# A change to a kernel

A Trainium2 kernel in raw Bass. Each change is traced through the code before it is run; then its result is given, and at the end why.

## The inputs

From the reference program:

~~~python
D_MODEL = 1024
BATCH = 1
SEQ = 1024
DEPTH = 1
DEC_BATCH = 8
DEC_SEQ = 4
PAST_LEN = 2048
PAGE_SIZE = 128
RW_HEADS = 8
RW_HEAD_DIM = 64
RW_WIDTH = RW_HEADS * RW_HEAD_DIM
DECAY_LORA = 64
A_LORA = 64
GATE_LORA = 128
RW_PROJ = 3 * RW_WIDTH + DECAY_LORA + A_LORA + GATE_LORA
RW_SPLITS = (RW_WIDTH, 2 * RW_WIDTH, 3 * RW_WIDTH, 3 * RW_WIDTH + DECAY_LORA, 3 * RW_WIDTH + DECAY_LORA + A_LORA)
LNX_EPS = 64e-5
MLA_HEADS = 8
QK_NOPE = 64
QK_ROPE = 32
V_DIM = 64
Q_LORA = 384
KV_LORA = 256
MLA_WIDTH = MLA_HEADS * V_DIM
MLA_PROJ = Q_LORA + KV_LORA + QK_ROPE
MLA_SCALE = (QK_NOPE + QK_ROPE) ** -0.5
ROPE_THETA = 10000.0
Q_BLOCK = 128
IN_PROJ = MLA_PROJ + RW_PROJ
MIX_WIDTH = RW_WIDTH + MLA_WIDTH
N_MEM = 256
MEM_HEADS = 4
MEM_HEAD_DIM = D_MODEL // MEM_HEADS
MEM_SCALE = MEM_HEAD_DIM ** -0.5
D_FF = 2816
CONV_W = 3
NORM_EPS = 1e-6
kernel_name = 'hymba_rwkv7_mla_memory_convffn_step'
~~~

The reference program's inputs, by name, type and shape:

~~~text
x_prompt: float32 [1, 1024, 1024]
x_sample: float32 [8, 4, 1024]
cache_mla_latent: float32 [1, 160, 128, 256]
cache_mla_krope: float32 [1, 160, 128, 32]
cache_mem_k: float32 [1, 8, 256, 4, 256]
cache_mem_v: float32 [1, 8, 256, 4, 256]
state_rwkv: float32 [1, 8, 8, 64, 64]
state_rwkv_shift: float32 [1, 8, 1792]
state_ffn_conv: float32 [1, 8, 2, 5632]
page_table: int32 [8, 16]
mem_prompt: float32 [1, 256, 1024]
g_mix: float32 [1, 1024]
w_in: float32 [1, 1024, 2464]
q_norm_g: float32 [1, 384]
kv_norm_g: float32 [1, 256]
w_uq: float32 [1, 384, 768]
w_ukv: float32 [1, 256, 1024]
g_mla_out: float32 [1, 512]
rw_mu: float32 [1, 1792]
rw_w0: float32 [1, 512]
rw_w2: float32 [1, 64, 512]
rw_a0: float32 [1, 512]
rw_a2: float32 [1, 64, 512]
rw_g2: float32 [1, 128, 512]
rw_k_k: float32 [1, 512]
rw_k_a: float32 [1, 512]
rw_r_k: float32 [1, 8, 64]
rw_lnx_g: float32 [1, 512]
rw_lnx_b: float32 [1, 512]
w_o: float32 [1, 1024, 1024]
g_mem_q: float32 [1, 1024]
g_mem_kv: float32 [1, 1024]
w_mq: float32 [1, 1024, 1024]
w_mk: float32 [1, 1024, 1024]
w_mv: float32 [1, 1024, 1024]
w_mo: float32 [1, 1024, 1024]
g_ffn: float32 [1, 1024]
w_up: float32 [1, 1024, 5632]
conv_w: float32 [1, 3, 5632]
conv_b: float32 [1, 5632]
w_down: float32 [1, 2816, 1024]
g_final: float32 [1024]
~~~

## The kernel

This version passes the check below. Parts that the changes do not touch are left out, as marked.

~~~python
from contextlib import ExitStack
import numpy as np
import concourse.bass as bass
from concourse import mybir
F32 = mybir.dt.float32
FR = mybir.dt.float32r
I32 = mybir.dt.int32
ALU = mybir.AluOpType
ACT = mybir.ActivationFunctionType
AX = mybir.AxisListType.X
P = 128
D = 1024
TP, NB, TSEQ = 1024, 8, 4
# ... lines 14 to 17 left out
NH, HD = 8, 64
# ... lines 19 to 24 left out
CH = 64
NCH = TP // CH
# ... lines 27 to 29 left out
NM, MH, MD = 256, 4, 256
# ... lines 31 to 46 left out
MK = {}
# ... lines 48 to 106 left out
        self.psum = ctx.enter_context(nc.psum_tensor("psum", [P, 8 * 512], F32))
        self.bank = [self.psum[:, i * 512:(i + 1) * 512] for i in range(8)]
    def sb(self, ctx, name, shape, dt=F32):
        return ctx.enter_context(self.nc.sbuf_tensor(name, shape, dt))
    def at(self, base, name, shape, dt=F32, words=0):
        return self.nc.alloc_sbuf_tensor_at(name, shape, dt, offset=base + 4 * words)
# ... lines 113 to 137 left out
        self.k, self.S = k, {x: k.sem(f"{name}_{x}") for x in ("sums", "root", "inv")}
# ... lines 139 to 152 left out
class TokenScale:
    W = C3 // 4
    def __init__(self, k, name, ctx):
        self.k, self.S = k, {x: k.sem(f"{name}_{x}") for x in ("sums", "root", "inv", "wide", "copied")}
# ... lines 157 to 162 left out
    def widen(self, pe, n, bank):
        W = self.W
# ... lines 165 to 170 left out
    def act(self, act):
        act.wait_ge(self.S["sums"], 1)
        act.activation(self.col[0:self.W, :], self.k.bank[7][0:self.W, 0:T // self.W], ACT.Sqrt,
                       bias=self.k.mask("eps", 1, self.W), scale=1.0 / D).then_inc(self.S["root"], 1)
# ... lines 175 to 177 left out
    def dve(self, dve):
        dve.wait_ge(self.S["root"], 1)
        dve.reciprocal(self.col[0:self.W, :], self.col[0:self.W, :]).then_inc(self.S["inv"], 1)
class NextInput:
    def __init__(self, k, name, gain, H, L, sq):
        self.k, self.gain, self.H, self.L, self.sq = k, gain, H, L, sq
        self.S = {x: k.sem(f"{name}_{x}") for x in ("high", "squared", "low", "added")}
# ... lines 185 to 191 left out
    def dve(self, dve, m):
        x = self.k.x[:, bass.ds(m, 1), :]
        dve.wait_ge(self.S["high"], m + 1)
        dve.scalar_tensor_tensor(self.L[:, bass.ds(m, 1), :], x, self.k.vecs[:, bass.ds(VEC[self.gain] + m, 1)],
                                 self.H[:, bass.ds(m, 1), :].bitcast(F32), ALU.mult, ALU.subtract).then_inc(self.S["low"], 1)
# ... lines 197 to 204 left out
def linear_stage(k, name, w, ep, H, L, slot, part, rows=None, nxt=None, then=()):
# ... lines 206 to 208 left out
    with ExitStack() as ctx:
        norm = TokenScale(k, rows, ctx) if rows else None
        with nc.Block() as block:
# ... lines 212 to 257 left out
            def _(dve):
                def rest(m):
                    dve.wait_ge(w_high, m)
                    dve.tensor_tensor(part[:, m % 2, 1], slot[:, m % 2], part[:, m % 2, 0].bitcast(F32), ALU.subtract).then_inc(w_low, 1)
# ... lines 262 to 282 left out
def proj_stage(k, H, L, x, wide, wv_at, mpw_at):
# ... lines 284 to 286 left out
    S = {n: k.sem(f"pj_{n}") for n in (
        "masks", "vecs", "rot", "sh_in", "w_high", "w_low", "high", "squared", "added", "low", "x_sums", "x_root", "x_inv",
        "made", "taken", "n_sq", "n_added", "n_sums", "n_root", "n_inv", "n_done", "rope", "last", "diff", "first", "shifted", "zero")}
# ... lines 290 to 302 left out
    with ExitStack() as ctx:
# ... lines 304 to 306 left out
        with nc.Block() as block:
# ... lines 308 to 431 left out
            def _(dve):
# ... lines 433 to 436 left out
                def prepare(n, i):
                    dve.wait_ge(S["high"], DK * n + i + 1)
                    dve.wait_ge(S["squared"], DK * n + i + 1)
                    dve.scalar_tensor_tensor(third(L[:, i, :], n), third(x[:, i, :], n), k.vec("g_mix", i),
                                             third(H[:, i, :], n).bitcast(F32), ALU.mult, ALU.subtract).then_inc(S["low"], 1)
# ... lines 442 to 486 left out
                def shift(i):
# ... lines 488 to 491 left out
                    dve.tensor_tensor(t[:, :, 1:T], p[:, :, 0:T - 1], p[:, :, 1:T], ALU.subtract).then_inc(S["diff"], 1)
                    dve.tensor_scalar(t[:, :, 0:1], p[:, :, 0:1], -1.0, None, ALU.mult)
                    dve.wait_ge(S["diff"], i + 1)
                    dve.tensor_tensor(t[:, :, TP:T:TSEQ], sh0[:, one, :], p[:, :, TP:T:TSEQ], ALU.subtract).then_inc(S["first"], 1)
# ... lines 496 to 537 left out
def mla_prompt_stage(k, free_y, cq_low, qabs, qrope):
    nc, io = k.nc, k.io
    S = {n: k.sem(f"mp_{n}") for n in (
        "cq_high", "cq_low", "w_high", "w_low", "q_made", "k_made", "v_made", "ukt_made", "qabs_made", "q_taken", "qr_cos", "qr_sin", "qr_taken",
        "k_taken", "v_taken", "masks", "ukt_taken", "qabs_taken", "s_made", "maxed", "m_ready", "e_done", "r_done",
        "t_made", "t_taken", "o_made", "o_taken", "ot_made", "ot_taken", "kr_there", "out")}
# ... lines 544 to 547 left out
    with ExitStack() as ctx:
# ... lines 549 to 564 left out
        with nc.Block() as block:
            @block.sync
            def _(sp):
                def load(h, j):
                    sp.dma_start(uq[:, j], io["w_uq"][bass.ds(h, 1)].rearrange("a p n -> p (a n)")).then_inc(w_in[j], 16)
                    sp.dma_start(ukv[:, j].rearrange("p k n -> p (k n)"),
                                 io["w_ukv"][bass.ds(h, 1)].rearrange("a p n -> p (a n)")).then_inc(w_in[j], 16)
# ... lines 572 to 582 left out
            def _(pool):
                def divide(i, j, free=True):
# ... lines 585 to 591 left out
                    pool.tensor_tensor(uqp[:, j, 1], uq[:, j], uqp[:, j, 0].bitcast(F32), ALU.subtract).then_inc(S["w_low"], 1)
# ... lines 593 to 598 left out
            def _(pe):
# ... lines 600 to 672 left out
                def values(h, i):
                    pe.wait_ge(S["t_taken"], NG * h + GSUM[i] + 2)
                    pe.wait_ge(S["o_taken"], TILES * h + i + 1)
# ... lines 676 to 678 left out
                    mm.then_inc(S["o_made"], 1)
                def outputs(h, g):
                    pe.wait_ge(S["o_taken"], TILES * h + 4 * g + 5)
# ... lines 682 to 777 left out
            def _(dve):
                for n in range(3):
                    for i in range(QK):
                        dve.wait_ge(S["cq_high"], QK * n + i + 1)
                        dve.tensor_tensor(third(cq_low[:, i, :], n), third(cq[:, i, :], n), third(cq_high[:, i, :], n).bitcast(F32),
                                          ALU.subtract).then_inc(S["cq_low"], 1)
                dve.sem_inc(S["o_taken"], 1)
# ... lines 785 to 818 left out
                def head(it, j, follows=True):
                    h = 2 * it + j
                    for i in range(TILES):
# ... lines 822 to 829 left out
                        dve.wait_ge(S["o_made"], TILES * h + i + 1)
                        dve.wait_ge(S["r_done"], TILES * h + i + 1)
                        dve.tensor_scalar(ot[:, i, j * HD:(j + 1) * HD], B[6][:, 0:HD], rinv[:, i:i + 1], None, ALU.mult)\
                           .then_inc(S["o_taken"], 1)
# ... lines 834 to 847 left out
def mla_sample_stage(k, free_y, free_cq, qabs, qrope, gates):
    nc, io = k.nc, k.io
    R = NH * TSEQ
    GP, GC, NQ, NSLOT = 4, 4 * PAGE, NPG // 4, 3
    S = {n: k.sem(f"ms_{n}") for n in (
        "pg", "w", "gates", "kr0", "qd_zero", "qd", "stack", "big", "minus", "new_made", "nsc", "nmax", "nk",
        "tr_made", "tr_taken", "t_made", "t_taken", "u_taken", "s_made", "gm", "rm", "dm", "b_made", "m_ready", "e_done", "l_sum", "l_diag",
        "pn_made", "pn_taken", "pt_made", "pt_taken", "o_made", "o_taken", "ot_made", "r_done", "ot_taken", "uv_made")}
# ... lines 856 to 863 left out
    ident, ones = k.mask("ident"), k.mask("ones")
    rw, X = k.rw, {n: k.sem(f"sh_{n}") for n in ("diff", "first")}
    with ExitStack() as ctx:
# ... lines 867 to 899 left out
        def load_keys(eng, e):
            eng.wait_ge(S["pg"], 16)
            for b in range(NB):
                if b >= NSLOT:
                    eng.wait_ge(S["o_made"], b - NSLOT + 1)
                for n in LOADED[e]:
                    load_page(eng, e, b, b % NSLOT, n)
        with nc.Block() as block:
# ... lines 908 to 921 left out
            def _(pe):
# ... lines 923 to 945 left out
                def rope_keys(b, n):
# ... lines 947 to 951 left out
                    pe.transpose(xb[:, n * P:(n + 1) * P],
                                 kr[:, b % NSLOT, GP * n:GP * (n + 1), :].rearrange("p a c -> p (a c)"), ident).then_inc(S["tr_made"], 1)
# ... lines 954 to 976 left out
                def probabilities(b):
# ... lines 978 to 980 left out
                    pe.transpose(pn_ps, sc[:, j, GC:], ident).then_inc(S["pn_made"], 1)
# ... lines 982 to 984 left out
                def outputs(b):
# ... lines 986 to 992 left out
                    pe.matmul(o_ps, pnT[:, :], new[:, :], start=False, stop=True, skip_group_check=True).then_inc(S["o_made"], 1)
                def turn_outputs(b):
                    pe.wait_ge(S["l_diag"], b + 1)
                    pe.wait_ge(S["o_taken"], b + 1)
# ... lines 997 to 1042 left out
            def _(act):
# ... lines 1044 to 1070 left out
                for b in range(NB):
                    for n in range(NQ):
# ... lines 1073 to 1078 left out
                        if n and b < NB - 1:
                            if n == 1 and b + 1 >= NSLOT:
                                act.wait_ge(S["o_made"], b + 2 - NSLOT)
# ... lines 1082 to 1085 left out
            def _(dve):
                dve.memset(qd[:, :, :, :], 0.0).then_inc(S["qd_zero"], 1)
                dve.memset(nsc[:, :], NEG).then_inc(S["minus"], 1)
                dve.reduce_sum(stack[:, :], ident.rearrange("p (g r) -> p r g", g=GP), AX).then_inc(S["stack"], 1)
# ... lines 1090 to 1103 left out
                dve.tensor_tensor(tmp[:, :, 1:T], p[:, :, 0:T - 1], p[:, :, 1:T], ALU.subtract).then_inc(X["diff"], 1)
                dve.tensor_scalar(tmp[:, :, 0:1], p[:, :, 0:1], -1.0, None, ALU.mult)
                dve.wait_ge(X["diff"], 1)
                dve.tensor_tensor(tmp[:, :, TP:T:TSEQ], k.sh0[:, m:RWK, :], p[:, :, TP:T:TSEQ], ALU.subtract).then_inc(X["first"], 1)
                dve.wait_ge(X["first"], 1)
                dve.scalar_tensor_tensor(p[:, :, 0:T], tmp[:, :, 0:T], k.vec("rw_mu", m), p[:, :, 0:T], ALU.mult, ALU.add)
                def maximum(b):
# ... lines 1111 to 1115 left out
                    dve.tensor_scalar(dm[:, :], ident, stat[:, 1:2], -SCALE, ALU.mult, ALU.mult).then_inc(S["dm"], 1)
# ... lines 1117 to 1131 left out
                def take_outputs(b):
                    dve.wait_ge(S["o_made"], b + 1)
                    dve.tensor_copy(ol[:, :], o_ps).then_inc(S["o_taken"], 1)
# ... lines 1135 to 1162 left out
def rwkv_prep_stage(k, c, a, kk, keep, tail, w2):
    nc, io, rw = k.nc, k.io, k.rw
    B = k.bank
    S = {n: k.sem(f"rp_{n}") for n in (
        "keep", "own", "zero", "half", "tanh", "z_made", "z_taken", "a_made", "a_taken", "kk", "sq", "ss_made",
        "root", "inv", "bc_made", "bc_taken", "m_squared", "m_sums", "m_added", "m_root", "m_inv", "m_wide", "m_row")}
# ... lines 1169 to 1173 left out
    G, NT = 4, (T + P - 1) // P
# ... lines 1175 to 1178 left out
    with ExitStack() as ctx:
# ... lines 1180 to 1196 left out
        with nc.Block() as block:
# ... lines 1198 to 1224 left out
            def _(pe):
                ident, ones, ends = k.mask("ident"), k.mask("ones", 1), k.mask("pick", 2)
                def gates(q):
                    for n in range(3):
# ... lines 1229 to 1235 left out
                        pe.matmul(B[2 + i % 2][:, 0:C3], w2[64:128, q * P:(q + 1) * P], third(rw[64:128, 12, 0:T], n),
                                  start=True, stop=True).then_inc(S["a_made"], 1)
# ... lines 1238 to 1336 left out
            def _(act):
                def gates(q):
                    for n in range(3):
# ... lines 1340 to 1343 left out
                        act.wait_ge(S["a_made"], i + 1)
# ... lines 1345 to 1417 left out
            def _(dve):
# ... lines 1419 to 1424 left out
                def memory_low(i):
                    dve.wait_ge(M["high"], i + 1)
                    dve.scalar_tensor_tensor(low[:, i, :], mem[:, i, :], k.vec("g_mem_kv", i), high[:, i, :].bitcast(F32),
                                             ALU.mult, ALU.subtract).then_inc(M["low"], 1)
                def rest(s):
                    dve.wait_ge(M["w_high"], s + 1)
                    dve.tensor_tensor(part[:, s % NP, 1], slot[:, s % 2], part[:, s % NP, 0].bitcast(F32), ALU.subtract)\
# ... lines 1432 to 1460 left out
                def keys_scaled(q):
# ... lines 1462 to 1469 left out
                    own(dve.tensor_scalar(t[:, :], aq, 1.0, hb[:, 2 * G + q:2 * G + q + 1], ALU.subtract, ALU.mult))
# ... lines 1471 to 1509 left out
                rest(10)
                keys_scaled(1)
                rest(11)
                rest(12)
                keys_scaled(2)
                mla_added()
                rest(13)
                mla_inverse()
                rest(14)
                keys_scaled(3)
                rest(15)
# ... lines 1521 to 1538 stand in the diff
        ex_ = k.sb(ctx, "rc_exp", [P, 2, 3, 4, CH])
        end = k.sb(ctx, "rc_end", [P, 4, 1])
        prev = k.sb(ctx, "rc_prev", [P, 4, CH])
        KR_ = k.sb(ctx, "rc_KR", [P, 2, 4, 2, CH])
        BK_ = k.sb(ctx, "rc_BK", [P, 2, 4, 3, CH])
        A4_ = k.sb(ctx, "rc_A4", [P, 2, 4, 4, CH])
        W_ = k.sb(ctx, "rc_W", [P, 2, 4, 3, CH])
        tm_ = k.sb(ctx, "rc_tm", [P, 2, 4, 4, CH])
        MV_t = k.sb(ctx, "rc_MV", [P, 2, 4, CH])
        WT_t = k.sb(ctx, "rc_WT", [P, 2, 4, CH])
        SA, St, S1 = [k.at(tail, f"rc_{n}", [P, 4, CH], words=4 * CH * i) for i, n in enumerate(("SA", "S", "S1"))]
        mla_high, mla_low = k.mla_high, k.mla_low
        assert nc.sbuf_base <= mh_at
        pairs = lambda hf: (2 * hf, 2 * hf + 1)
        def pe_products(pe, c_):
# ... lines 1554 to 1577 stand in the diff
                i = 2 * c_ + hf + 1
                pe.wait_ge(S["l_taken"], i)
                pe.wait_ge(S["a_taken"], i)
                pe.wait_ge(S["vt_taken"], i)
                for q, p in enumerate(pairs(hf)):
                    if levels > 2:
                        for h in HALF:
                            pe.matmul(PY[hf][h, at(128 * q)], W[h, p, N_, :], A4[h, p, 0, :], start=True, stop=True)
                    for h in HALF:
                        pe.matmul(PY[hf][h, at(128 * q + 64)], A4[h, p, 0, :], W[h, p, N_, :], start=True, stop=True)
                    for h in HALF:
                        mm = pe.matmul(PY[hf][h, at(MV_ + 64 * q)], A4[h, p, 2, :], tm[h, p, 2, :], start=True, stop=True)
                mm.then_inc(S["lev_made"], 1)
        def pe_levels(pe, c_, levels):
            W, tm = W_[:, c_ % 2], tm_[:, c_ % 2]
            for lev in range(1, levels):
                for hf in range(2):
# ... lines 1595 to 1597 left out
                    pe.wait_ge(S["t_taken"], 12 * c_ + 2 * (lev - 1) + hf + 1)
                    for q, p in enumerate(pairs(hf)):
                        for h in HALF:
                            mm = pe.matmul(PV[hf][h, at(64 * q)], W[h, p, N_, :], W[h, p, TT_, :], start=True, stop=True)
                        if lev < levels - 2:
                            for h in HALF:
                                pe.matmul(PY[hf][h, at(128 * q)], W[h, p, N_, :], W[h, p, NT_, :], start=True, stop=True)
                        if lev < levels - 1:
                            for h in HALF:
                                mm = pe.matmul(PY[hf][h, at(128 * q + 64)], W[h, p, NT_, :], W[h, p, N_, :], start=True, stop=True)
                    mm.then_inc(S["lev_made"], 1)
# ... lines 1609 to 1616 stand in the diff
            if n == 0:
                if not isinstance(c_, int) or c_ >= 2:
                    act.wait_ge(S["bd"], 5 * (c_ - 1))
                act.activation(ex_[:, sl, 0], c[:, :, tok], ACT.Exp, scale=DECAY).then_inc(S["exp"], 1)
            elif n == 1:
                act.activation(ex_[:, sl, 1], c[:, :, tok], ACT.Exp, scale=-DECAY).then_inc(S["exp"], 1)
            else:
                act.wait_ge(S["prev"], c_ + 1)
                act.activation(ex_[:, sl, 2], prev[:, :, :], ACT.Exp, scale=DECAY).then_inc(S["exp"], 1)
        def act_common(act, c_, sl, ahead=True, levels=LEVELS):
            W, tm, MV, WT = W_[:, sl], tm_[:, sl], MV_t[:, sl], WT_t[:, sl]
            for hf in range(2):
                pp = slice(2 * hf, 2 * hf + 2)
                act.wait_ge(S["vt_made"], 2 * c_ + hf + 1)
                act.activation(tm[:, pp, :, :].rearrange("p q a n -> p (q a n)"), PY[hf], ACT.Copy).then_inc(S["vt_taken"], 1)
# ... lines 1632 to 1634 left out
            for lev in range(levels - 1):
                for hf in range(2):
                    pp = slice(2 * hf, 2 * hf + 2)
                    act.wait_ge(S["lev_made"], 12 * c_ + 2 * lev + hf + 1)
                    if lev < levels - 2:
                        act.activation(W[:, pp, 0:2, :].rearrange("p q a n -> p q (a n)"), two(PY[hf], 0, 128), ACT.Copy)\
                           .then_inc(S["n_taken"], 1)
                    else:
                        act.activation(W[:, pp, N_, :], two(PY[hf], 0, 128)[:, :, CH:], ACT.Copy).then_inc(S["n_taken"], 1)
                    if lev == 0:
                        act.activation(MV[:, pp, :], two(PY[hf], MV_), ACT.Copy).then_inc(S["mv_taken"], 1)
                if ahead and lev == 0:
                    exponential(act, c_ + 1, 1 - sl, 2)
            if ahead:
                act.wait_ge(S["s_ready"], 4 * (c_ + 1))
                act.activation(end[:, :, :], c[:, :, bass.ds(c_ * CH + CH, 1)], ACT.Exp, scale=DECAY).then_inc(S["end"], 1)
            for hf in range(2):
                pp = slice(2 * hf, 2 * hf + 2)
                act.wait_ge(S["wt_made"], 2 * c_ + hf + 1)
                act.activation(WT[:, pp, :], two(PY[hf], WT_), ACT.Copy).then_inc(S["wt_taken"], 1)
        def decay_before(dve, c_):
            tok = bass.ds(c_ * CH, CH)
            dve.tensor_tensor(prev[:, :, :], c[:, :, tok], keep[:, tok].unsqueeze(1).broadcast_to([P, 4, CH]), ALU.mult)\
               .then_inc(S["prev"], 1)
        def scaled(dve, c_, sl, n):
            tok = bass.ds(c_ * CH, CH)
            KR, BK, ex = KR_[:, sl], BK_[:, sl], ex_[:, sl]
            if n == 0:
                ins = dve.tensor_copy(BK[:, :, 2, :], rw[:, 8:12, tok])
            elif n == 1:
                dve.wait_ge(S["exp"], 3 * c_ + 1)
                ins = dve.tensor_tensor(KR[:, :, 1, :], rw[:, 0:4, tok], ex[:, 0], ALU.mult)
            elif n == 2:
                dve.wait_ge(S["exp"], 3 * c_ + 2)
                ins = dve.scalar_tensor_tensor(BK[:, :, 0, :], b[:, :, tok], 0.5, ex[:, 1], ALU.mult, ALU.mult)
            elif n == 3:
                ins = dve.tensor_tensor(BK[:, :, 1, :], rw[:, 4:8, tok], ex[:, 1], ALU.mult)
            else:
                dve.wait_ge(S["exp"], 3 * c_ + 3)
                ins = dve.tensor_tensor(KR[:, :, 0, :], kk[:, :, tok], ex[:, 2], ALU.mult)
            ins.then_inc(S["bd"], 1)
        def dve_masks(dve, c_, sl, g):
            W, A4 = W_[:, sl], A4_[:, sl]
            for hf in range(2):
                i, pp = 2 * c_ + hf + 1, slice(2 * hf, 2 * hf + 2)
                dve.wait_ge(S["a_made"], i)
                dve.tensor_tensor(W[:, pp, N_, :], two(PV[hf], L_RAW), rm[:, g, 0, :].unsqueeze(1).broadcast_to([P, 2, CH]),
                                  ALU.mult).then_inc(S["l_taken"], 1)
                dve.tensor_tensor(A4[:, pp, :, :].rearrange("p q (j a) n -> p (q j) (a n)", j=2),
                                  PX[hf].rearrange("p (q n) -> p q n", q=4),
                                  rm[:, g, 1:3, :].rearrange("p a n -> p (a n)").unsqueeze(1).broadcast_to([P, 4, P]), ALU.mult)\
                   .then_inc(S["a_taken"], 1)
                dve.wait_ge(S["a_taken"], i)
                dve.scalar_tensor_tensor(W[:, pp, TT_, :], A4[:, pp, 0, :], -1.0,
                                         rm[:, g, 3, :].unsqueeze(1).broadcast_to([P, 2, CH]), ALU.mult, ALU.add)\
                   .then_inc(S["t_taken"], 1)
        def dve_levels(dve, c_, sl, ahead=True, levels=LEVELS):
            W = W_[:, sl]
            for lev in range(1, levels):
                for hf in range(2):
                    pp = slice(2 * hf, 2 * hf + 2)
                    dve.wait_ge(S["lev_made"], 12 * c_ + 2 * lev + hf + 1)
                    dve.wait_ge(S["t_taken"], 12 * c_ + 2 * (lev - 1) + hf + 1)
                    dve.tensor_tensor(W[:, pp, TT_, :], W[:, pp, TT_, :], two(PV[hf], 0), ALU.add)\
                       .then_inc(S["t_taken"], 1)
                if ahead and lev <= 4:
                    scaled(dve, c_ + 1, 1 - sl, lev - 1)
# ... lines 1702 to 1710 stand in the diff
                dve.wait_ge(S["o_made"], 2 * c_ + hf + 1)
# ... lines 1712 to 1718 stand in the diff
                sp.dma_start(rm[:, :, :, :].rearrange("p a b n -> p (a b n)"), io["rwmasks"]).then_inc(S["masks"], 16)
                sp.wait_ge(S["s_ready"], 4 * (NCH + 1))
                for j, h in enumerate(HALF):
                    sp.dma_start(io["o_rwkv_p"].rearrange("(q j) k v -> j k q v", j=2)[j], St[h, :, :]).then_inc(S["out"], 16)
                sp.wait_ge(S["out"], 32)
                sp.wait_ge(k.mem_out, 32)
            @block.gpsimd
            def _(pool):
                pool.memset(St[:, :, :], 0.0).then_inc(S["zero"], 1)
                own = Chain(pool, S["m_own"])
                for c_ in range(NCH):
                    i, n = c_ // 4, c_ % 4 * (T // 4)
                    col = slice(n, n + T // 4)
                    pool.wait_ge(S["s_ready"], 4 * max(c_ + 1, 2))
                    x, high = k.mla[:, i, col], mla_high[:, i, col]
                    own(pool.tensor_tensor(x, x, k.acc[:, col], ALU.mult))
                    own(pool.tensor_tensor(x, x, k.vec("g_mla_out", i).broadcast_to([P, T // 4]), ALU.mult))
                    own(pool.tensor_tensor(high, x, k.mask("ones", 1).broadcast_to([P, T // 4]), ALU.mult))
                    own(pool.tensor_tensor(mla_low[:, i, col], x, high.bitcast(F32), ALU.subtract))
            @block.tensor
            def _(pe):
                def solution(c_):
# ... lines 1741 to 1771 stand in the diff
                    if c_:
                        solution(c_ - 1)
                    pe_first_level(pe, c_, LEVELS)
                    if c_:
                        outputs(c_ - 1)
                    pe_levels(pe, c_, LEVELS)
                solution(NCH - 1)
                outputs(NCH - 1)
            @block.scalar
            def _(act):
                def old_state(c_):
                    act.wait_ge(S["s_ready"], 4 * (c_ + 1))
                    act.wait_ge(S["end"], c_ + 1)
                    for p in range(4):
                        act.activation(S1[:, p, :], St[:, p, :], ACT.Copy, scale=end[:, p, :]).then_inc(S["s1"], 1)
# ... lines 1787 to 1789 left out
                with act.Fori(0, NCH // 2 - 1) as i:
# ... lines 1791 to 1793 left out
                old_state(NCH - 2)
                act_common(act, NCH - 1, 1)
                old_state(NCH - 1)
            @block.vector
            def _(dve):
                dve.wait_ge(S["masks"], 16)
                dve.wait_ge(S["zero"], 1)
                dve.sem_inc(S["s_ready"], 4)
                dve.sem_inc(S["o_taken"], 2)
# ... lines 1803 to 1813 left out
                with dve.Fori(0, NCH // 2 - 1) as i:
                    chunk(2 * i + 1, 1)
                    chunk(2 * i + 2, 0)
                chunk(NCH - 1, 1)
                dve_solution(dve, NCH - 1)
                dve_state(dve, NCH - 1)
        SB = k.at(free_b, "rc_SB", [P, 4, NB, CH])
        EX = k.at(free_kk, "rc_EX", [P, 2, NB, CH])
        bm = k.sb(ctx, "rc_bm", [P, NB])
        G = NCH
        KR, A4, W, tm, MV, WT, ex = KR_[:, 0], A4_[:, 0], W_[:, 0], tm_[:, 0], MV_t[:, 0], WT_t[:, 0], ex_[:, 0]
        PT, PS = (PU[0], PV[0], PU[1], PV[1]), (PX[0], PX[1], PX[0], PX[1])
        with nc.Block() as block:
            @block.sync
            def _(sp):
                sp.dma_start(bm[:, :], io["batchmask"]).then_inc(S["masks"], 16)
                for p in range(4):
                    for j, h in enumerate(HALF):
# ... lines 1832 to 1834 left out
            def _(pool):
                for p in range(4):
                    pool.wait_ge(S["ns_done"], p + 1)
                    for j, h in enumerate(HALF):
# ... lines 1839 to 1841 left out
            def _(pe):
# ... lines 1843 to 1846 left out
                for p in range(4):
                    pe.wait_ge(S["wt_taken"], 2 * G + p // 2 + 1)
                    ut = PT[p]
                    for h in HALF:
                        pe.matmul(ut[h, at(0)], MV[h, p, :], W[h, p, TT_, :], start=True, stop=True)
                    for n in range(NB):
                        t = slice(n * TSEQ, (n + 1) * TSEQ)
                        for h in HALF:
                            mm = pe.matmul(ut[h, t], SB[h, p, n, :], WT[h, p, t], start=False, stop=True,
# ... lines 1856 to 1858 left out
                    for i, h in enumerate(HALF):
                        mm = pe.matmul(PY[p // 2][h, at(64 * (p % 2))], S1[h, p, :], ident[i], start=True, stop=True)
                    mm.then_inc(S["sx_made"], 1)
                    pe.wait_ge(S["sx_taken"], p + 1)
                    o = ut[:, at(O_)]
                    for h in HALF:
                        pe.matmul(o[h, :], SA[h, p, :], A4[h, p, 1, :], start=True, stop=False)
                    for h in HALF:
                        pe.matmul(o[h, :], tm[h, p, 2, :], A4[h, p, 3, :], start=False, stop=True)
                    for n in range(NB):
                        t = slice(n * TSEQ, (n + 1) * TSEQ)
                        for h in HALF:
                            mm = pe.matmul(o[h, t], SB[h, p, n, :], KR[h, p, 1, t], start=False, stop=True, skip_group_check=True)
                    mm.then_inc(S["o_made"], 1)
# ... lines 1873 to 1875 left out
                    for h in HALF:
                        pe.matmul(PS[p][h, :], tm[h, p, 0, :], EX[h, 0].rearrange("p b v -> p (b v)"), start=True, stop=False)
                    for h in HALF:
                        mm = pe.matmul(PS[p][h, :], tm[h, p, 1, :], EX[h, 1].rearrange("p b v -> p (b v)"), start=False, stop=True)
                    mm.then_inc(S["ns_made"], 1)
            @block.scalar
            def _(act):
                act_common(act, G, 0, False, 2)
                for p in range(4):
                    act.wait_ge(S["sx_made"], p + 1)
                    act.activation(SA[:, p, :], PY[p // 2][:, at(64 * (p % 2))], ACT.Copy).then_inc(S["sx_taken"], 1)
            @block.vector
            def _(dve):
# ... lines 1889 to 1891 left out
                for p in range(4):
# ... lines 1893 to 1897 left out
                    for j, x in enumerate((SA[:, p, :], tm[:, p, 2, :])):
                        dve.tensor_tensor(EX[:, j], x.unsqueeze(1).broadcast_to([P, NB, CH]),
                                          bm[:, :].unsqueeze(2).broadcast_to([P, NB, CH]), ALU.mult).then_inc(S["ex"], 1)
                    dve.wait_ge(S["o_made"], 2 * NCH + p + 1)
# ... lines 1902 to 1907 left out
                    dve.tensor_tensor(sb, sb, last.unsqueeze(2).broadcast_to([P, NB, CH]), ALU.mult).then_inc(S["ns_done"], 1)
def out_stage(k, y, spare, m_high, m_low, mh_at, q_slot, q_part):
    nc, io, rw, x, mla = k.nc, k.io, k.rw, k.x, k.mla
    B = k.bank
    S = {n: k.sem(f"ro_{n}") for n in (
        "g2", "sig", "gated", "mean", "c_done", "sq", "var", "root", "inv", "rk", "made", "step", "done",
        "y_high", "y_low", "w_high", "w_low", "u_made", "taken", "n_high", "n_sq", "n_low", "n_added",
        "q_first", "q_second", "q_high", "q_low")}
    G, NS, NW, W, HW = 4, 4, 3, C3 // 4, D // 2
# ... lines 1917 to 1934 left out
    with ExitStack() as ctx:
        part = k.sb(ctx, "wo_part", [P, NS, 2, HW], FR)
        with nc.Block() as block:
# ... lines 1938 to 1960 left out
            def _(pe):
                ident, ends = k.masks[0:W, MK["ident"]:MK["ident"] + W], k.mask("pick", 2)
# ... lines 1963 to 2020 left out
            def _(act):
# ... lines 2022 to 2051 left out
                act.activation(vi[0:W], B[2][0:W, 0:12 * 8].rearrange("p (j n) -> p j n", j=12), ACT.Sqrt,
                               bias=k.mask("lnx_eps", 1, W), scale=1.0 / HD).then_inc(S["root"], 1)
# ... lines 2054 to 2069 left out
            def _(dve):
# ... lines 2071 to 2113 left out
                def following(m):
                    dve.wait_ge(S["n_high"], m + 1)
                    dve.scalar_tensor_tensor(m_low[:, m, :], x[:, m, :], k.vec("g_mem_q", m), m_high[:, m, :].bitcast(F32),
                                             ALU.mult, ALU.subtract).then_inc(S["n_low"], 1)
# ... lines 2118 to 2139 left out
                dve.reciprocal(vi[0:W], vi[0:W]).then_inc(S["inv"], 1)
# ... lines 2141 to 2151 left out
                for i in range(units // 2, units):
# ... lines 2153 to 2156 left out
                    if i == units - 4:
                        dve.wait_ge(S["q_high"], 1)
                        dve.tensor_tensor(q_part[:, 0, 1], q_slot[:, 0], q_part[:, 0, 0].bitcast(F32), ALU.subtract).then_inc(S["q_low"], 1)
# ... lines 2160 to 2165 left out
def memory_attention_stage(k, q, kmT, vm, H, L, qt, pr, w, slot, part):
# ... lines 2167 to 2171 left out
    S = {n: k.sem(f"ma_{n}") for n in names + ("q_there",)}
# ... lines 2173 to 2175 left out
    HALF = MH // 2
    with ExitStack() as ctx:
# ... lines 2178 to 2180 left out
        st = k.sb(ctx, "ma_st", [P, 2, 4, MH])
# ... lines 2182 to 2192 left out
        with nc.Block() as block:
            @block.sync
            def _(sp):
# ... lines 2196 to 2201 left out
                with sp.Fori(1, NB // 2) as it:
                    for j in range(2):
                        sp.wait_ge(Z["o_made"], 2 * it + j - 1)
# ... lines 2205 to 2210 left out
            def _(pe):
# ... lines 2212 to 2226 left out
                def values(i, a):
                    pe.wait_ge(S["t_taken"], 2 * i + a + 2)
                    pe.wait_ge(S["o_taken"], 2 * i + a + 1)
# ... lines 2230 to 2233 left out
                    mm.then_inc(S["o_made"], 1)
                def step(i, j, next1, next2, next3):
                    pe.wait_ge(kv_in[j], 16 * (i - j + 2))
                    pe.wait_ge(Z["o_taken"], i + 1)
# ... lines 2238 to 2256 left out
                    mm.then_inc(Z["o_made"], 1)
# ... lines 2258 to 2262 left out
                pe.wait_ge(Z["o_taken"], N + 1)
# ... lines 2264 to 2267 left out
            def _(act):
                act.sem_inc(S["t_taken"], 1)
                def queries(i, j):
                    act.wait_ge(S["s_made"], i - 1)
                    act.activation(qt[:, j, :, :], q[:, :, bass.ds(i * P, P)], ACT.Copy).then_inc(S["q_there"], 1)
# ... lines 2273 to 2300 left out
                act.wait_ge(Z["o_made"], N - 1)
                act.activation(part[:, 0, 0], slot[:, 0], ACT.Copy).then_inc(w_high, 1)
            @block.vector
            def _(dve):
                dve.sem_inc(S["o_taken"], 2)
                dve.memset(zo[:, :], 0.0).then_inc(Z["o_taken"], 1)
                def maxima(i, j):
# ... lines 2308 to 2311 left out
                    dve.tensor_scalar(st[:, j, 1, :], st[:, j, 0, :], -MSCALE, None, ALU.mult).then_inc(S["m_ready"], 1)
                def divide(i, j):
                    dve.wait_ge(S["e_done"], MH * (i + 1))
                    dve.reciprocal(st[:, j, 3, :], st[:, j, 2, :]).then_inc(S["r_done"], 1)
# ... lines 2316 to 2318 left out
                def put(tiles, cols, ps, S, n):
                    dve.wait_ge(S["o_made"], n + 1)
                    dve.tensor_copy(H[:, tiles, cols], ps).then_inc(S["o_high"], 1)
                    dve.wait_ge(S["o_high"], n + 1)
                    dve.tensor_tensor(L[:, tiles, cols], ps, H[:, tiles, cols].bitcast(F32), ALU.subtract).then_inc(S["o_taken"], 1)
                def step(i, j, next1, next2, next3):
# ... lines 2325 to 2341 left out
                    dve.wait_ge(Z["o_made"], i + 1)
                    dve.tensor_tensor(zo[:, :], zo[:, :], z_o, ALU.add).then_inc(Z["o_taken"], 1)
                    if not next1:
                        dve.wait_ge(w_high, 1)
                        dve.tensor_tensor(part[:, 0, 1], slot[:, 0], part[:, 0, 0].bitcast(F32), ALU.subtract).then_inc(w_low, 1)
# ... lines 2347 to 2357 left out
def ffn_stage(k, H, L, hid, hid_full):
# ... lines 2359 to 2365 left out
    S = {n: k.sem(f"ff_{n}") for n in (
        "past_in", "zero", "w_high", "w_low", "up_made", "up_taken", "past", "u_free", "c_first", "c_mid", "c_done", "cap", "tanh",
        "g_done", "hid_full", "hid_high", "hid_low", "down_made", "down_taken",
        "squared", "added", "out")}
# ... lines 2370 to 2372 left out
    with ExitStack() as ctx:
# ... lines 2374 to 2383 left out
        with nc.Block() as block:
# ... lines 2385 to 2442 left out
            def _(act):
# ... lines 2444 to 2460 left out
                def first_tap(i, j):
# ... lines 2462 to 2471 left out
                    act.activation(cv[:, j, :], u[:, j, 2:U], ACT.Identity, bias=k.vecs[:, bass.ds(b0, 1)],
                                   scale=k.vecs[:, bass.ds(w2, 1)]).then_inc(S["c_first"], 1)
# ... lines 2474 to 2514 left out
            def _(dve):
# ... lines 2516 to 2521 left out
                def rest(dst, j, n_tile):
                    dve.wait_ge(S["w_high"], n_tile + 1)
                    dve.tensor_tensor(dst[:, 1], slot[:, j], dst[:, 0].bitcast(F32), ALU.subtract).then_inc(S["w_low"], 1)
# ... lines 2525 to 2555 left out
                def multiply(i, q, buf, between=lambda n: None):
# ... lines 2557 to 2570 left out
                    dve.tensor_tensor(low, full, high.bitcast(F32), ALU.subtract).then_inc(S["hid_low"], 1)
# ... lines 2572 to 2761 left out
def kernel(**inputs):
# ... lines 2763 to 2803 left out
    st = lambda a, n: tile(a.reshape(n, NH, HD, HD).transpose(0, 1, 3, 2))[None]
# ... lines 2805 to 2810 left out
~~~

## The check

Each version is built for the chip and then run in the instruction-level simulator with its race detector on. The run must end, and the outputs must be finite and agree with the reference within bounds. A version can fail by a data race, a semaphore race, a deadlock, NaN or inf, wrong values, a read of memory that it has not written, or a refusal by the build. The simulator fills memory that was never written with NaN and refuses most reads of bytes that still belong to an earlier tile.

## Change 1, to the kernel above

~~~diff
--- before.py
+++ after.py
@@ -1521,18 +1521,21 @@
 LEVELS = 6
 DECAY = -0.5 * float(np.exp(-0.5))
 HALF = slice(0, HD), slice(HD, P)
+def tokens(c_, hf):
+    return HALF[::-1] if hf and c_ < NCH else HALF
 def rwkv_chunk_stage(k, c, b, kk, keep, free_b, free_kk, tail, mh_at):
     nc, io, rw = k.nc, k.io, k.rw
     S = {n: k.sem(f"rc_{n}") for n in (
         "masks", "zero", "prev", "exp", "bd", "a_made", "vt_made", "a_taken", "l_taken", "vt_taken",
         "lev_made", "n_taken", "t_taken", "mv_taken", "wt_made", "wt_taken", "sa_made", "sa_taken",
-        "o_made", "o_taken", "end", "s1", "s_ready", "out",
+        "o_made", "o_taken", "sa_first", "o_first", "end", "s1", "s_ready", "out",
         "ut_made", "ut_taken", "m_own", "sb_in", "sx_made", "sx_taken", "ex", "ns_made", "sum", "ns_done")}
     NT_, N_, TT_ = 0, 1, 2
     PX, PY, PV, PU = [[k.bank[4 * hf + n] for hf in range(2)] for n in range(4)]
     two = lambda bank, lo, w=CH: bank[:, lo:lo + 2 * w].rearrange("p (q n) -> p q n", q=2)
     at = lambda n, w=CH: slice(n, n + w)
     L_RAW, MV_, WT_, SA_, ST_, O_ = 128, 256, 384, 0, 128, 256
+    SA2_, O2_ = 256, 384
     ident = [k.masks[h, MK["ident"] + j * HD:MK["ident"] + (j + 1) * HD] for j, h in enumerate(HALF)]
     with ExitStack() as ctx:
         rm = k.sb(ctx, "rc_masks", [P, 2, 4, CH])
@@ -1554,24 +1557,30 @@
             sl = c_ % 2
             KR, BK = KR_[:, sl], BK_[:, sl]
             pe.wait_ge(S["bd"], 5 * (c_ + 1))
-            for hf in range(2):
-                for q, p in enumerate(pairs(hf)):
-                    for j in range(2):
-                        for h in HALF:
-                            pe.matmul(PX[hf][h, at(256 * q + 128 * j, 128)], BK[h, p, j, :],
+            for q in range(2):
+                for j in range(2):
+                    for hf in range(2):
+                        p = 2 * hf + q
+                        for h, t in zip(HALF, tokens(c_, hf)):
+                            pe.matmul(PX[hf][t, at(256 * q + 128 * j, 128)], BK[h, p, j, :],
                                       KR[h, p].rearrange("p a n -> p (a n)"), start=True, stop=True)
-                    for h in HALF:
-                        mm = pe.matmul(PV[hf][h, at(L_RAW + 64 * q)], KR[h, p, 0, :], BK[h, p, 0, :], start=True, stop=True)
-                mm.then_inc(S["a_made"], 1)
-            for hf in range(2):
-                if c_:
-                    pe.wait_ge(S["wt_taken"], 2 * (c_ - 1) + hf + 1)
-                for q, p in enumerate(pairs(hf)):
-                    for j in range(4):
-                        for i, h in enumerate(HALF):
-                            mm = pe.matmul(PY[hf][h, at(256 * q + 64 * j)], BK[h, p, j, :] if j < 3 else KR[h, p, 0, :], ident[i],
+                for hf in range(2):
+                    p = 2 * hf + q
+                    for h, t in zip(HALF, tokens(c_, hf)):
+                        mm = pe.matmul(PV[hf][t, at(L_RAW + 64 * q)], KR[h, p, 0, :], BK[h, p, 0, :], start=True, stop=True)
+                    if q:
+                        mm.then_inc(S["a_made"], 1)
+            if c_:
+                pe.wait_ge(S["wt_taken"], 2 * c_)
+            for q in range(2):
+                for j in range(4):
+                    for hf in range(2):
+                        p = 2 * hf + q
+                        for i, (h, t) in enumerate(zip(HALF, tokens(c_, hf))):
+                            mm = pe.matmul(PY[hf][t, at(256 * q + 64 * j)], BK[h, p, j, :] if j < 3 else KR[h, p, 0, :], ident[i],
                                            start=True, stop=True)
-                mm.then_inc(S["vt_made"], 1)
+                        if q and j == 3:
+                            mm.then_inc(S["vt_made"], 1)
         def pe_first_level(pe, c_, levels):
             W, A4, tm = W_[:, c_ % 2], A4_[:, c_ % 2], tm_[:, c_ % 2]
             for hf in range(2):
@@ -1609,8 +1618,8 @@
             for hf in range(2):
                 pe.wait_ge(S["t_taken"], 12 * c_ + 2 * (levels - 1) + hf + 1)
                 for q, p in enumerate(pairs(hf)):
-                    for h in HALF:
-                        mm = pe.matmul(PY[hf][h, at(WT_ + 64 * q)], tm[h, p, 3, :], W[h, p, TT_, :], start=True, stop=True)
+                    for h, t in zip(HALF, tokens(c_, hf)):
+                        mm = pe.matmul(PY[hf][h, at(WT_ + 64 * q)], tm[t, p, 3, :], W[t, p, TT_, :], start=True, stop=True)
                 mm.then_inc(S["wt_made"], 1)
         def exponential(act, c_, sl, n):
             tok = bass.ds(1 + c_ * CH, CH)
@@ -1702,9 +1711,12 @@
                     if lev == 4:
                         scaled(dve, c_ + 1, 1 - sl, 4)
         def dve_solution(dve, c_):
-            for hf in range(2):
-                dve.wait_ge(S["sa_made"], 2 * c_ + hf + 1)
-                dve.tensor_scalar(SA[:, 2 * hf:2 * hf + 2, :], two(PU[hf], SA_), -1.0, None, ALU.mult).then_inc(S["sa_taken"], 1)
+            dve.wait_ge(S["sa_made"], 2 * c_ + 1)
+            dve.tensor_scalar(SA[:, 0:2, :], two(PU[0], SA_), -1.0, None, ALU.mult).then_inc(S["sa_taken"], 1)
+            dve.wait_ge(S["sa_made"], 2 * c_ + 2)
+            dve.tensor_scalar(SA[:, 2:4, :], two(PU[1], SA_), -1.0, None, ALU.mult).then_inc(S["sa_first"], 1)
+            dve.wait_ge(S["sa_first"], c_ + 1)
+            dve.tensor_tensor(SA[:, 2:4, :], SA[:, 2:4, :], two(PV[1], SA2_), ALU.subtract).then_inc(S["sa_taken"], 1)
         def dve_state(dve, c_):
             dve.wait_ge(S["s1"], 4 * (c_ + 1))
             for hf in range(2):
@@ -1712,7 +1724,11 @@
                 for q, p in enumerate(pairs(hf)):
                     dve.scalar_tensor_tensor(St[:, p, :], PU[hf][:, at(ST_ + 64 * q)], end[:, p, :], S1[:, p, :],
                                              ALU.mult, ALU.add).then_inc(S["s_ready"], 1)
-                dve.tensor_copy(c[:, 2 * hf:2 * hf + 2, bass.ds(1 + c_ * CH, CH)], two(PU[hf], O_)).then_inc(S["o_taken"], 1)
+                out = c[:, 2 * hf:2 * hf + 2, bass.ds(1 + c_ * CH, CH)]
+                dve.tensor_copy(out, two(PU[hf], O_)).then_inc(S["o_first"] if hf else S["o_taken"], 1)
+                if hf:
+                    dve.wait_ge(S["o_first"], c_ + 1)
+                    dve.tensor_tensor(out, out, two(PV[hf], O2_), ALU.add).then_inc(S["o_taken"], 1)
         with nc.Block() as block:
             @block.sync
             def _(sp):
@@ -1741,31 +1757,40 @@
                     W, MV, WT = W_[:, c_ % 2], MV_t[:, c_ % 2], WT_t[:, c_ % 2]
                     pe.wait_ge(S["s_ready"], 4 * (c_ + 1))
                     pe.wait_ge(S["o_taken"], 2 * (c_ + 1))
-                    for hf in range(2):
-                        pe.wait_ge(S["wt_taken"], 2 * c_ + hf + 1)
-                        for q, p in enumerate(pairs(hf)):
-                            for h in HALF:
-                                pe.matmul(PU[hf][h, at(SA_ + 64 * q)], W[h, p, TT_, :], MV[h, p, :], start=True, stop=False)
-                            for h in HALF:
-                                mm = pe.matmul(PU[hf][h, at(SA_ + 64 * q)], WT[h, p, :], St[h, p, :], start=False, stop=True)
-                        mm.then_inc(S["sa_made"], 1)
+                    pe.wait_ge(S["wt_taken"], 2 * c_ + 2)
+                    for q in range(2):
+                        for hf in range(2):
+                            for t in tokens(c_, hf):
+                                pe.matmul(PU[hf][t, at(SA_ + 64 * q)], W[t, 2 * hf + q, TT_, :], MV[t, 2 * hf + q, :],
+                                          start=True, stop=(hf == 1))
+                        for hf in range(2):
+                            p = 2 * hf + q
+                            out = PV[hf][:, at(SA2_ + 64 * q)] if hf else PU[hf][:, at(SA_ + 64 * q)]
+                            for h, t in zip(HALF, tokens(c_, hf)):
+                                mm = pe.matmul(out[t, :], WT[h, p, :], St[h, p, :], start=(hf == 1), stop=True)
+                            if q:
+                                mm.then_inc(S["sa_made"], 1)
                 def outputs(c_):
                     KR, A4, tm = KR_[:, c_ % 2], A4_[:, c_ % 2], tm_[:, c_ % 2]
-                    for hf in range(2):
-                        pe.wait_ge(S["sa_taken"], 2 * c_ + hf + 1)
-                        for q, p in enumerate(pairs(hf)):
-                            st, o = at(ST_ + 64 * q), at(O_ + 64 * q)
-                            for h in HALF:
-                                pe.matmul(PU[hf][h, st], tm[h, p, 0, :], SA[h, p, :], start=True, stop=False)
-                            for h in HALF:
-                                pe.matmul(PU[hf][h, st], tm[h, p, 1, :], tm[h, p, 2, :], start=False, stop=True)
-                            for h in HALF:
-                                pe.matmul(PU[hf][h, o], St[h, p, :], KR[h, p, 1, :], start=True, stop=False)
-                            for h in HALF:
-                                pe.matmul(PU[hf][h, o], SA[h, p, :], A4[h, p, 1, :], start=False, stop=False)
-                            for h in HALF:
-                                mm = pe.matmul(PU[hf][h, o], tm[h, p, 2, :], A4[h, p, 3, :], start=False, stop=True)
-                        mm.then_inc(S["o_made"], 1)
+                    pe.wait_ge(S["sa_taken"], 2 * c_ + 2)
+                    for q in range(2):
+                        st, o = at(ST_ + 64 * q), at(O_ + 64 * q)
+                        each = [(hf, 2 * hf + q, h, t) for hf in range(2) for h, t in zip(HALF, tokens(c_, hf))]
+                        for hf, p, h, t in each:
+                            pe.matmul(PU[hf][h, st], tm[t, p, 0, :], SA[t, p, :], start=True, stop=False)
+                        for hf, p, h, t in each:
+                            pe.matmul(PU[hf][h, st], tm[t, p, 1, :], tm[t, p, 2, :], start=False, stop=True)
+                        for hf, p, h, t in each:
+                            out = PV[hf][h, at(O2_ + 64 * q)] if hf else PU[hf][h, o]
+                            pe.matmul(out, St[h, p, :], KR[h, p, 1, :], start=True, stop=(hf == 1))
+                        for hf, p, h, t in each:
+                            pe.matmul(PU[hf][h, o], SA[t, p, :], A4[t, p, 1, :], start=(hf == 1), stop=False)
+                        for hf in range(2):
+                            p = 2 * hf + q
+                            for h, t in zip(HALF, tokens(c_, hf)):
+                                mm = pe.matmul(PU[hf][h, o], tm[t, p, 2, :], A4[t, p, 3, :], start=False, stop=True)
+                            if q:
+                                mm.then_inc(S["o_made"], 1)
                 pe.wait_ge(S["zero"], 1)
                 for c_ in range(NCH):
                     pe_products(pe, c_)
~~~

### Trace

1. The hunks, in order.
 - `tokens(c_, hf)` gives the swapped halves for `hf == 1` and `c_ < NCH` (16). Semaphores `sa_first` and `o_first` are added. `SA2_, O2_ = 256, 384` are new columns in bank `PV[1]`.
 - `pe_products`: loops reordered, and hf 1 outputs go to partitions `t` of `PX[1]`, `PV[1]`, `PY[1]`. The per-half `wt_taken` wait becomes `2 * c_`.
 - WT matmul: reads `tm[t]`, `W[t]`, writes `PY[hf][h]`.
 - `dve_solution`: hf 1 becomes two ops, reading `PU[1]` and then `PV[1]` at `SA2_`.
 - `dve_state`: hf 1 output is a copy from `PU[1]`, then an add of `PV[1]` at `O2_`.
 - `solution` and `outputs`: loops reordered, hf 1 partial sums split between `PU[1]` and `PV[1]`.

2. Does the partition swap stay consistent? For hf 1, head half h leaves A4, W, N and tm on partitions t. `pe_first_level` multiplies `A4[h]` with `W[h]` and `tm[h]`, all swapped alike, so MV is on t too. WT is `tm[t].T @ W[t]` written to h, so WT holds k on the original half, matching `St[h]`. In `solution`, `W[t]` with `MV[t]` writes `PU[1][t]`, and `WT[h]` with `St[h]` writes `PV[1][t]`, so SA is on t. In `outputs`, `tm[t]` with `SA[t]` goes to `PU[1][h]`, the layout of St. `ident[i]` follows h, the contraction side. The mask contents of `rm` are not printed; the two halves need equal masks, and the passing layout applies one head per half. The layout closes on these lines.

3. The arithmetic for hf 1. Before: SA = -(TT·MV + WT·St). Now `SA[:, 2:4] = -PU[1]`, then `SA - PV[1]`: the same. For O, `PV[1]` gets St·KR and `PU[1]` gets SA·A4 + tm·A4 with `start=(hf == 1)`. The add restores the sum.

4. Written bits. In `solution` q = 0, `PU[0]` opens with `start=True` and its second matmul closes it before q = 1 starts in the same bank. In `outputs`, the ST group of a q is closed before its O group opens, and O closes before the next q. Heads of one hf are on different quadrants. `PV[1]` writes are all single matmuls with start. Nothing loses a partial sum.

5. Semaphore counts. `sa_taken` still rises by 2 per chunk, and `outputs` waits `2 * c_ + 2`. `o_taken` starts at 2 and rises 2 per chunk (one for hf 0, one after the add). `sa_first` and `o_first` rise once per chunk and are waited at `c_ + 1`, closing the in-place reads on VectorE. At chunk 16 products wait `wt_taken` 32 = 2·16, reached after chunk 15. No count is short.

6. Two row tiles into one bank × quadrant? In `PU[1]`, `solution` uses rows t to columns t, and `outputs` uses rows t to columns h; the `sa_taken` wait stands between. In `PV[1]`, products and SA2 use rows h to t, while O2 and the levels use rows h to h; again `sa_taken` and `a_taken` stand between. In `PY[1]`, `vt_taken` separates transposes from the first level. TensorE against itself holds.

7. TensorE against VectorE in bank `PV[1]`. The Trainium skill's PSUM page states that two engines on the same bank × quadrant at once raise a collision, even at disjoint columns, so guards go by bank and not by address. Until now bank PV carried only L_RAW and level products, each read guarded before the next write. What guards the new uses?

8. First place, c_ = 1. PE runs products(1), which signals `a_made` 3 and 4, then the transposes, then `solution(0)`, which writes `PV[1]` columns 256–383. Its waits are `s_ready` 4, `o_taken` 2 and `wt_taken` 2. The first two are already met by `dve.sem_inc(S["s_ready"], 4)` and `dve.sem_inc(S["o_taken"], 2)`, and the third comes from ScalarE after chunk 0's WT. Meanwhile `dve_masks` for chunk 1 waits only `a_made` and reads `two(PV[1], L_RAW)`. The PE wait on `l_taken` is in `pe_first_level`, which comes after `solution(0)`. Nothing orders the `PV[1]` write with the L_RAW read, on all 128 partitions of one bank.

9. Could VectorE's program order close it? The body of `chunk` is left out. But PE takes no signal that follows `dve_masks(1)` before `solution(0)`, so no placement there helps unless the masks come after `dve_solution(0)`. In that case VectorE would read L_RAW after `sa_made`, which would order it; this depends on the unseen body.

10. Second place, same chunk. `outputs(0)` writes `PV[1]` columns 384–511 and signals `o_made` 2; `pe_levels(1)` follows directly. At lev = 1, hf = 1 it waits `t_taken` 12 + 0 + 2 = 14, from `dve_masks(1)`, plus waits in lines left out. Those guard `W` and PY by their position. It then writes `PV[1]` columns 0–127. `dve_state(0)` after `o_made` 2 runs two St updates and a copy, waits `o_first`, then reads `two(PV[1], O2_)`. No PE wait on `o_taken` precedes the level write; `o_taken` is next waited in `solution(1)`. Before, `dve_state` read only `PU`, which that wait does cover.

11. Timing of the second place. After `o_made` 2, PE has only lev 1 of hf 0 to do before touching `PV[1]`, while VectorE has several small ops first. The level writes therefore land about when, or before, the O2 read starts. A middle chunk, c_ = 8, is the same: `t_taken` 98 is already met by its masks. The last `outputs(15)` has no levels behind it and is clean. The bytes are disjoint, so values survive byte-wise, but the bank access is unordered.

12. The remaining places. `sa_made` for hf 0 rises before the last `PV[1]` matmuls; VectorE then reads `PU[0]`, another bank. `a_made` and `vt_made` for half 0 likewise leave PE in other banks than the ones then read. These hold. Operands: each new VectorE op takes one PSUM input, which is legal.

13. Weighing. Layout, sums, counts and bits hold. The fault is bank sharing in `PV[1]`: SA2 against the L_RAW read and, more surely, level 1 writes against the O2 read, both from chunk 1 on. The forecast is an unordered access pair reported as a PSUM bank conflict. The residual doubt is a wait inside the unprinted lines of `pe_levels` or `chunk`.

Verdict before the run: it fails with a data race (chance of passing: 24 in 100).

### Result

The version failed with a data race.

~~~text
PsumBankConflict: PSUM bank conflict (core 0): DVE READ(psum) and the earlier PE WRITE(psum) both use PSUM bank 6, partitions 0-31, and nothing orders them: the earlier instruction is PE instruction #4118 and engine DVE is only synchronized with PE instructions through #4070.
Prior Instruction I-10584 :  PE Matmult out=[dt.float32@psum_set+3392:[[4096, 64], [1, 64]]] in=[dt.float32@rc_S_10132_set+16576:[[256, 64], [1, 64]], dt.float32@rc_WT_set+32960:[[512, 64], [1, 64]]] start_tensor_calc=True stop_tensor_calc=True tile_size=(64, 64) tile_position=(64, 0)  update:S[rc_sa_made]++1
Current Instruction I-15094 : DVE TensorTensor wait:S[rc_a_made]>=R[DVE_tmp_15091] out=[dt.float32@rc_W_set+1216:[[1536, 128], [192, 2], [1, 64]]] in=[dt.float32@psum_set+3200:[[4096, 128], [1, 128]], dt.float32@rc_masks_set:[[512, 128], [0, 2], [1, 64]]] op=AluOpType.mult  update:S[rc_l_taken]++1
~~~

## Trying a fix

Step 8 found this: PE #4118 writes `PV[1]` (bank 6) at 3392, `SA2_ + 64`, while VectorE, synchronized through #4070, reads `L_RAW` at 3200. `solution` needs both `l_taken`. Step 10's `O2_` is mended too, by `PX[1]` and an `o_taken` wait.

~~~diff
--- before.py
+++ after.py
@@ -1558,4 +1558,6 @@
             KR, BK = KR_[:, sl], BK_[:, sl]
             pe.wait_ge(S["bd"], 5 * (c_ + 1))
+            if c_ > 1:
+                pe.wait_ge(S["o_taken"], 2 * c_)
             for q in range(2):
                 for j in range(2):
@@ -1729,5 +1731,5 @@
                 if hf:
                     dve.wait_ge(S["o_first"], c_ + 1)
-                    dve.tensor_tensor(out, out, two(PV[hf], O2_), ALU.add).then_inc(S["o_taken"], 1)
+                    dve.tensor_tensor(out, out, two(PX[hf], O2_), ALU.add).then_inc(S["o_taken"], 1)
         with nc.Block() as block:
             @block.sync
@@ -1759,4 +1761,5 @@
                     pe.wait_ge(S["o_taken"], 2 * (c_ + 1))
                     pe.wait_ge(S["wt_taken"], 2 * c_ + 2)
+                    pe.wait_ge(S["l_taken"], 2 * min(c_ + 2, NCH))
                     for q in range(2):
                         for hf in range(2):
@@ -1782,5 +1785,5 @@
                             pe.matmul(PU[hf][h, st], tm[t, p, 1, :], tm[t, p, 2, :], start=False, stop=True)
                         for hf, p, h, t in each:
-                            out = PV[hf][h, at(O2_ + 64 * q)] if hf else PU[hf][h, o]
+                            out = PX[hf][h, at(O2_ + 64 * q)] if hf else PU[hf][h, o]
                             pe.matmul(out, St[h, p, :], KR[h, p, 1, :], start=True, stop=(hf == 1))
                         for hf, p, h, t in each:
~~~

`l_taken` reaches `2 * (c_ + 2)` after the next chunk's masks, and 32 at the end. `PX[1]` is free from the `a_taken` wait in `pe_first_level` until the next products, which now wait for the `O2_` read. The same `o_taken` count is due in the following `solution`, and a cycle looks unlikely. The main risks are a deadlock, if masks follow `dve_solution` in the left-out `chunk`, which the message makes unlikely, and wrong values from the swapped layout, hidden until now. Chance of passing: 80 in 100.

The patched version passed the check.

The run confirms that the patched version passes and that the deadlock the forecast feared does not occur; it was not run on a chip. The `l_taken` wait cures the reported fault. The patch gives up overlap: by the `l_taken` wait `solution(c_ - 1)` now waits for chunk c_'s masks. No run tested the `O2_` hunks alone, so that second fault is not proven. The swapped layout stays.

## Why change 1 failed

The rule that decides the case is that two engines on one PSUM bank and quadrant must be ordered, even at disjoint columns. The Trainium skill's PSUM page states it. Before change 1, `solution` wrote only `PU`, so an L_RAW read still under way in `PV[1]` shared no bank with it.

A chip would be harmed when the accesses overlap, since that page reports error 1004 and wrong read data; not run on one.

The trace in hindsight. The forecast was right, and step 8 decided it: it names the exact pair, bank and semaphores.

Step 7 is false: "Until now bank PV carried only L_RAW and level products". The sample block's `PT = (PU[0], PV[0], PU[1], PV[1])` also puts `ut` and its outputs there. For the same reason step 4's "`PV[1]` writes are all single matmuls with start" holds only in the prompt block: the sample block accumulates in that bank with `start=False`.

The result settles step 9's doubt: the unprinted body of `chunk` does not order this pair.

The second fault, steps 10 and 11, was not reported and not run on its own; it rested partly on unprinted lines of `pe_levels` and on guessed timing. The patched version removes the pair: O2 moved to `PX[1]`, and `pe_products` waits `o_taken` at `2 * c_` before rewriting that bank.

To carry over. When a change puts a new partial result into free columns of a PSUM bank, list every access to that whole bank in the same quadrants, and check that the new write and the new read are each ordered with every access that a different engine makes.
